# A change to a kernel

A Trainium2 kernel in raw Bass. Each change is traced through the code before it is run; then its result is given, and at the end why.

## The inputs

From the reference program:

~~~python
D_MODEL = 1024
BATCH = 1
SEQ = 512
DEPTH = 2
DEC_BATCH = 8
DEC_SEQ = 8
PAST_LEN = 256
PAGE_SIZE = 128
N_MIXERS = 2
N_A_LAYERS = (DEPTH + 1) // 2
N_B_LAYERS = DEPTH // 2
A_HEADS = 8
A_KDIM = 128
A_VDIM = 256
A_QK_WIDTH = A_HEADS * A_KDIM
A_V_WIDTH = A_HEADS * A_VDIM
A_CHUNK = 32
B_GROUPS = ((128, 1), (512, 4), (2048, 16))
B_HEADS_PER_GROUP = 4
B_HEAD_DIM = 128
B_N_HEADS = len(B_GROUPS) * B_HEADS_PER_GROUP
B_WIDTH = B_N_HEADS * B_HEAD_DIM
B_QBLOCK = 128
ROPE_THETA = 10000.0
EPS = 1e-6
kernel_name = 'hgrn2_dilated_swa_adaln_decode_step'
_drawn_inputs = setup_inputs
def setup_inputs(seed: int = 0) -> dict:
    key = jax.random.key(seed)
    ks = jax.random.split(key, 24)
    nrm = jax.random.normal
    f32 = jnp.float32
    Hg, hd = B_HEADS_PER_GROUP, B_HEAD_DIM
    return {
        'x_prompt': nrm(ks[0], (BATCH, SEQ, D_MODEL), f32),
        'x_sample': nrm(ks[1], (DEC_BATCH, DEC_SEQ, D_MODEL), f32),
        'state_hgrn': 0.5 * nrm(ks[2], (N_A_LAYERS, DEC_BATCH, A_HEADS, A_KDIM, A_VDIM), f32),
        'cache_kv_w128': nrm(ks[3], (N_B_LAYERS, DEC_BATCH, min(128, PAST_LEN), 2, Hg, hd), f32),
        'cache_kv_w512': nrm(ks[4], (N_B_LAYERS, DEC_BATCH, min(512, PAST_LEN), 2, Hg, hd), f32),
        'cache_kv_w2048': nrm(ks[5], (N_B_LAYERS, DEC_BATCH, min(2048, PAST_LEN), 2, Hg, hd), f32),
        'c_prompt': nrm(ks[6], (BATCH, D_MODEL), f32),
        'c_sample': nrm(ks[7], (DEC_BATCH, D_MODEL), f32),
        'norm_w': 1.0 + 0.01 * nrm(ks[8], (DEPTH, D_MODEL), f32),
        'ada_w': 0.5 * D_MODEL ** -0.5 * nrm(ks[9], (DEPTH, D_MODEL, 3 * D_MODEL), f32),
        'ada_b': 0.01 * nrm(ks[10], (DEPTH, 3 * D_MODEL), f32),
        'a_lower_bounds': 0.1 * nrm(ks[11], (DEPTH, A_QK_WIDTH), f32),
        'a_w_in': D_MODEL ** -0.5 * nrm(ks[12], (N_A_LAYERS, D_MODEL, 2 * A_QK_WIDTH + 2 * A_V_WIDTH), f32),
        'a_b_f': 0.1 * nrm(ks[13], (N_A_LAYERS, A_QK_WIDTH), f32),
        'a_g_norm_w': 1.0 + 0.01 * nrm(ks[14], (N_A_LAYERS, A_VDIM), f32),
        'a_w_out': A_V_WIDTH ** -0.5 * nrm(ks[15], (N_A_LAYERS, A_V_WIDTH, D_MODEL), f32),
        'b_w_in': D_MODEL ** -0.5 * nrm(ks[16], (N_B_LAYERS, D_MODEL, 4 * B_WIDTH), f32),
        'b_q_norm_w': 1.0 + 0.01 * nrm(ks[17], (N_B_LAYERS, B_HEAD_DIM), f32),
        'b_k_norm_w': 1.0 + 0.01 * nrm(ks[18], (N_B_LAYERS, B_HEAD_DIM), f32),
        'b_w_out': B_WIDTH ** -0.5 * nrm(ks[19], (N_B_LAYERS, B_WIDTH, D_MODEL), f32),
    }
def setup_inputs(seed=0):
    import zlib
    import numpy as np
    out = dict(_drawn_inputs(seed))
    spreads = {}
    factors = {'cache_kv_w128': 5.913,
     'cache_kv_w512': 8.0,
     'cache_kv_w2048': 8.0,
     'norm_w': 5.781,
     'a_g_norm_w': 8.0,
     'b_q_norm_w': 8.0,
     'b_k_norm_w': 8.0,
     'a_b_f': 3.167}
    for name, (base, spread) in spreads.items():
        noise = np.random.default_rng([zlib.crc32(name.encode()), seed]).standard_normal(out[name].shape)
        drawn = base * np.exp(spread * noise) if base else spread * noise
        out[name] = __import__('jax').numpy.asarray(drawn.astype(out[name].dtype))
    for name, factor in factors.items():
        out[name] = (out[name] * factor).astype(out[name].dtype)
    return out
~~~

## The kernel

This version passes the check below. Parts that the changes do not touch are left out, as marked.

~~~python
from contextlib import ExitStack
import numpy as np
import concourse.bass as bass
from concourse import mybir
F32 = mybir.dt.float32
F32R = mybir.dt.float32r
U8 = mybir.dt.uint8
ALU = mybir.AluOpType
ACT = mybir.ActivationFunctionType
AX_X = mybir.AxisListType.X
P = 128
D = 1024
KD = D // P
TP = 512
DB, DS = 8, 8
TS = DB * DS
T = TP + TS
HT = T // 2
HP = TP // 2
HS = HP + TS
# ... lines 21 to 29 left out
BH, BHD = 12, 128
# ... lines 31 to 40 left out
def perm(ap):
    return ap.rearrange("p (i q r) -> p r q i", q=4, r=4)
def quarters(ap):
    return ap.rearrange("p (r q i) -> p r q i", r=4, q=4)
def constants():
# ... lines 46 to 60 left out
    half = BHD // 2
    inv = (np.float32(THETA) ** (-np.arange(half, dtype=np.float32) / np.float32(half))).astype(np.float32)
# ... lines 63 to 76 left out
    for g, (window, dil) in enumerate(WINDOWS):
# ... lines 78 to 97 left out
def program(nc, I, O):
    with ExitStack() as ctx:
        def sb(name, shape, dt=F32, stack=ctx):
            return stack.enter_context(nc.sbuf_tensor(name, shape, dt))
        def sem(name):
            return ctx.enter_context(nc.semaphore(name))
# ... lines 104 to 113 left out
        ident = sb("ident", [P, P])
# ... lines 115 to 128 left out
        PJ = ctx.enter_context(nc.psum_tensor("PJ", [P, 4, 512], F32))
        X = ctx.enter_context(nc.psum_tensor("X", [P, 4, 512], F32))
        ada_banks = (X[:, 3, :], PJ[:, 3, :])
        ada_t0 = X[:, 3, 0:16 * NC_].rearrange("p (m n) -> p m n", n=NC_)
        WARM = 12
        FIRST_ADA = ((0, X[:, 2, :]), (2, PJ[:, 3, :]), (1, X[:, 2, :]), (3, X[:, 0, :]))
# ... lines 135 to 173 left out
        prow_done, os_turned = sem("prow_done"), sem("os_turned")
# ... lines 175 to 186 left out
        zeros_done = sem("zeros_done")
# ... lines 188 to 190 left out
        def cols(w, k0, nk, c0, width):
            return w[k0 * P:(k0 + nk) * P, c0:c0 + width].rearrange("(k p) c -> p k c", p=P)
        def piece(key, w, k0, nk, c0, width, freed):
            stream.append((key, cols(w, k0, nk, c0, width), nk, width, freed))
        aw, ow, adaw = I["a_w_in"][0], I["a_w_out"][0], I["ada_w"]
        count = {"split": 0, "used": 0}
        def split_piece(key, w, k0, nk, c0, width, ticket):
            count["split"] += 1
            split_no[key] = (count["split"] - 1, ticket)
            piece(key, w, k0, nk, c0, width, (raw_split, count["split"]))
        def used_piece(key, w, k0, nk, c0, width):
            count["used"] += 1
            piece(key, w, k0, nk, c0, width, (raw_used, count["used"]))
# ... lines 204 to 255 left out
        index = {x[0]: n for n, x in enumerate(stream)}
# ... lines 257 to 262 left out
        def raw_of(key):
            n = index[key]
            nk, width = stream[n][2:4]
            return raw[:, n % RAWS, 0:nk * width].rearrange("p (k c) -> p k c", k=nk)
        def parts_of(key):
            i = split_no[key][0] % SPLITS
            nk, width = stream[index[key]][2:4]
            return [w[:, i, 0:nk * width].rearrange("p (k c) -> p k c", k=nk) for w in (w_hi, w_lo)]
# ... lines 271 to 296 left out
        def pj(t, n=HT):
            return PJ[:, 2 * (t % 2):2 * (t % 2) + 2, 0:n]
        def halves(ap):
            return ap.rearrange("p (e n) -> p e n", e=2)
        def project_T(t, key, ks=range(KD), cut=HT):
# ... lines 302 to 304 left out
            for k in ks:
                for i, (a, b) in enumerate(((wh, h_hi), (wh, h_lo), (wl, h_hi))):
                    for e in range(2):
                        n0, n1 = (0, cut) if e == 0 else (cut, T)
                        last = nc.tensor.matmul(PJ[:, 2 * s + e, 0:n1 - n0], a[:, k, :], b[:, k, n0:n1],
# ... lines 310 to 317 left out
        def project_rows(t, keys, tiles, out_of, between=None):
            begin(t)
            for tile in tiles:
                for k in range(KD):
# ... lines 322 to 324 left out
                    for i, (a, b) in enumerate(passes):
# ... lines 326 to 333 left out
        def add_halves(n, src, low, out):
# ... lines 335 to 338 left out
            nc.vector.tensor_tensor(out, *parts, ALU.add).then_inc(pj_read[1], 1)
        def project_ada(n, bank):
# ... lines 341 to 343 left out
            for k in range(KD):
                q = k % 4 * 32
                last = nc.tensor.matmul(PJ[q:q + 32, bank, n % 4 * P:n % 4 * P + P], scT[:, k, :], w[:, k, :],
# ... lines 347 to 365 left out
        def turn_ada_groups(c):
            nc.tensor.wait_ge(adr_done, c + 1)
            nc.tensor.wait_ge(ada_done, c)
            for q in range(4):
                last = nc.tensor.transpose(ada_banks[c // 11][:, q * P:(q + 1) * P], adr[:, q * P:(q + 1) * P], ident[:])
            last.then_inc(adt_done, 1)
        def read_ada(layer, m0, m1, src):
            nc.vector.tensor_tensor(ada[:, layer, m0:m1, :], src,
                                    adab[:, layer, m0:m1].unsqueeze(2).to_broadcast([P, m1 - m0, NC_]),
                                    ALU.add).then_inc(ada_done, 1)
        def read_ada_chunk(chain, c):
            nc.vector.wait_ge(adt_done, c + 1)
            groups = ada_banks[c // 11].rearrange("p (m q n) -> p m n q", q=4, n=32)
            chain(nc.vector.tensor_reduce(out=adsum[:], in_=groups[:, :, 0:NC_, :], axis=AX_X, op=ALU.add))
            read_ada(c // 6, c % 6 * 4, c % 6 * 4 + 4, adsum[:])
        def make_amp(layer, k0, k1):
            nc.vector.scalar_tensor_tensor(out=amp[:, k0:k1], in0=ada[:, layer, KD + k0:KD + k1, :], scalar=1.0,
                                           in1=normw[:, layer, k0:k1].unsqueeze(2).to_broadcast([P, k1 - k0, NC_]),
                                           op0=ALU.add, op1=ALU.mult).then_inc(amp_done, 1)
        def norm_pe(sq, k):
            pe = nc.tensor
            pe.wait_ge(n_sq, KD + k + 1)
            for e in range(2):
                last = pe.matmul(X[:, e, 0:HT], ones[:], sq[:, k % 2, e * HT:(e + 1) * HT],
# ... lines 390 to 393 left out
        def norm_square(xT, sq, k):
# ... lines 395 to 397 left out
            act.activation(sq[:, k % 2, :], xT[:, k, :], ACT.Square).then_inc(n_sq, 1)
        def second_norm_act(act, chain):
            act.wait_ge(n_ms, 5 + KD)
            chain(act.activation(halves(rn1[:]), X[:, 0:2, 0:HT], ACT.Ln, bias=eps[:, 0:1], scale=1.0 / D))
            act.activation(quarters(rnp[:, 0:TP]), perm(rn1[:, 0:TP]), ACT.Exp, scale=-0.5)
# ... lines 403 to 411 left out
        def amplify(m):
# ... lines 413 to 415 left out
            dve.tensor_scalar(quarters(xa[:, m, 0:TP]), perm(xT1[:, m, 0:TP]), amp[:, m, 0:1], None, ALU.mult)
            dve.tensor_tensor(seqs(xa[:, m, TP:T]), seqs(xT1[:, m, TP:T]),
                              amp[:, m, 1:].unsqueeze(2).to_broadcast([P, DB, DS]), ALU.mult).then_inc(n_xs, 1)
        def second_norm_dve(dve):
            def scale_x(k):
                dve.tensor_tensor(xa[:, k, :], xa[:, k, :], rnp[:], ALU.mult).then_inc(n_xr, 1)
            def low(k):
                dve.wait_ge(n_hx, KD + k + 1)
                dve.scalar_tensor_tensor(out=h_lo[:, k, 0:TP], in0=xa[:, k, 0:TP], scalar=ada[:, 1, k, 0:1],
                                         in1=h_hi[:, k, 0:TP].bitcast(F32), op0=ALU.add, op1=ALU.subtract).then_inc(n_lo, 1)
# ... lines 426 to 436 left out
            dve.tensor_tensor(xs, xs, ada[:, 1, 0:KD, 1:].unsqueeze(3).to_broadcast([P, KD, DB, DS]),
                              ALU.add).then_inc(n_hs, 1)
# ... lines 439 to 444 left out
        def x_turned(k):
            return PJ[:, 2 * (k % 2), :], PJ[:, 2 * (k % 2) + 1, 0:TS]
        def first_norm_pe(n):
# ... lines 448 to 453 left out
            for e in range(2):
                last = pe.matmul(X[:, e, 0:HT], ones[:], nsq[:, slot, e * HT:(e + 1) * HT], start=(n == 0), stop=(n == 4))
            last.then_inc(n_ms, 1)
        def first_pe(pe):
            pe.wait_ge(s_x[0], 32)
            for k in range(KD):
# ... lines 460 to 464 left out
                for t in range(CH):
                    pe.transpose(rows[:, t * P:(t + 1) * P], x_row[:, t, k * P:(k + 1) * P], ident[:])
                pe.transpose(seqs, x_row[0:TS, CH, k * P:(k + 1) * P], ident[0:TS, 0:TS]).then_inc(x_t, 1)
                if k == 3:
                    pe.wait_ge(par_in, 16 * len(PARAMS))
                    pe.transpose(X[:, 2, 0:NPAR], par_rows, ident[0:NPAR, 0:NPAR]).then_inc(par_t, 1)
# ... lines 471 to 496 left out
        def first_tickets(pe, k):
            pe.wait_ge(n_hx, k + 1)
            pe.wait_ge(n_lo, k + 1)
            for t in range(2):
                pe.wait_ge(raw_split, t + 1)
                wh, wl = parts_of(("w", 0, t))
                for i, (a, b) in enumerate(((wh, h_hi), (wh, h_lo), (wl, h_hi))):
                    for e in range(2):
                        last = pe.matmul(PJ[:, 2 * t + e, 0:HT], a[:, k, :], b[:, k, e * HT:(e + 1) * HT],
# ... lines 506 to 508 left out
        def first_act(act, chain):
            act.wait_ge(ones_done, 2)
            logs_and_exps()
            for k in range(KD):
# ... lines 513 to 515 left out
                act.activation(nsq[:, k % 4, :], xT[:, k, :], ACT.Square).then_inc(n_sq, 1)
# ... lines 517 to 519 left out
            chain(act.activation(halves(rn[:]), X[:, 0:2, 0:HT], ACT.Ln, bias=eps[:, 0:1], scale=1.0 / D))
# ... lines 521 to 534 left out
        def first_dve(dve, chain):
            def scale_x(k):
                dve.tensor_tensor(oz[:, k, 0:TP], xT[:, k, 0:TP], rn[:, 0:TP], ALU.mult).then_inc(n_xr, 1)
# ... lines 538 to 541 left out
            def amplitudes(half):
                k0, k1 = 4 * half, 4 * half + 4
                dve.wait_ge(adt_done, 2 * half + 2)
                read_ada(0, k0, k1, ada_t0[:, k0:k1])
                read_ada(0, KD + k0, KD + k1, ada_t0[:, KD + k0:KD + k1])
                dve.wait_ge(ada_done, 2 * half + 2)
                make_amp(0, k0, k1)
                dve.wait_ge(amp_done, half + 1)
# ... lines 550 to 552 left out
                dve.tensor_tensor(xs, xs, by(ada[:, 0, k0:k1, 1:]), ALU.add).then_inc(n_hs, 1)
            for k in range(KD):
                dve.wait_ge(x_t, k + 1)
                rows, seqs = x_turned(k)
                dve.tensor_copy(xT[:, k, 0:TP], rows)
                dve.tensor_copy(xT[:, k, TP:T], seqs).then_inc(x_sb, 1)
# ... lines 559 to 572 left out
            chain(dve.tensor_tensor(oz[:, 0:KD, TP:T], xT[:, :, TP:T],
# ... lines 574 to 583 left out
            chain(dve.tensor_tensor(lbr[:, 0], lb[:, 0], lb[:, 1], ALU.add))
            chain(dve.reciprocal(lbr[:, 1], lbr[:, 0]))
            chain(dve.tensor_tensor(lb[:, 0], lb[:, 0], lbr[:, 1], ALU.mult))
            chain(dve.tensor_scalar(lb[:, 1], lb[:, 0], -1.0, 1.0, ALU.mult, ALU.add))
# ... lines 588 to 598 left out
        xT = sb("xT0", [P, KD, T], stack=pro)
# ... lines 600 to 622 left out
        at = sb("at", [P, CH, P], stack=st)
# ... lines 624 to 669 left out
        def act_step(act, chain, h):
# ... lines 671 to 677 left out
            def z_sigmoid(h, j):
                act.wait_ge(pj_ready, ticket_w(h, 4 + j) + 1)
                act.activation(halves(oz[:, 2 * h + j, :]), pj(j), ACT.Sigmoid).then_inc(z_sig, 1)
# ... lines 681 to 685 left out
            if new:
# ... lines 687 to 692 left out
                act.activation(halves(q_[:, b]), pj(0), ACT.Sigmoid).then_inc(q_sig, 1)
# ... lines 694 to 710 left out
            if new:
# ... lines 712 to 714 left out
                act.activation(halves(fg[:]), pj(1), ACT.Sigmoid, bias=bf[:, h:h + 1]).then_inc(pj_read[1], 1)
# ... lines 716 to 723 left out
                act.activation(v_[:, b, 0:CH, :].rearrange("p c v -> p (c v)"),
                               PJ[:, 0:2, :].rearrange("p e n -> p (e n)"), ACT.Copy).then_inc(pj_read[0], 1)
# ... lines 726 to 736 left out
            if new:
# ... lines 738 to 740 left out
                low_half(h, PJ[:, 2, 0:ADV], v_low[:])
                act.wait_ge(raw_used, 4 + 4 * h)
                act.activation(adr[:], PJ[:, 3, :], ACT.Copy).then_inc(adr_done, 1)
# ... lines 744 to 757 left out
        def dve_gram(dve, chain, g, i):
# ... lines 759 to 761 left out
            for n in range(4 if i == 3 else 0):
                src = X[0:TS, 2, n * TS:(n + 1) * TS]
                if n == 0:
                    chain(dve.tensor_tensor(ats[:], src, ident[0:TS, 0:TS], ALU.mult))
# ... lines 766 to 768 left out
            if i == 0:
                ins = dve.tensor_tensor(at[:], src, ident[:].unsqueeze(1).to_broadcast([P, CH, P]), ALU.mult)
# ... lines 771 to 793 left out
        def dve_step(dve, chain, h):
# ... lines 795 to 802 left out
            def z_gate(h, j):
                dve.wait_ge(z_sig, 2 * h + j + 1)
                dve.tensor_tensor(halves(oz[:, 2 * h + j, :]), pj(j), halves(oz[:, 2 * h + j, :]),
                                  ALU.mult).then_inc(pj_read[j], 1)
            if new:
                dve.wait_ge(q_sig, h + 1)
                dve.tensor_tensor(halves(q_[:, b]), pj(0), halves(q_[:, b]), ALU.mult).then_inc(pj_read[0], 1)
# ... lines 810 to 829 left out
            if new:
                ahead(4)
                wait_read(dve, ticket_w(h, 1))
                chain(dve.tensor_scalar(fg[:], fg[:], lb[:, 1, h:h + 1], lb[:, 0, h:h + 1], ALU.mult, ALU.add))
                if h >= 2:
                    dve.wait_ge(lv_done, XS * (h - 1))
                dve.tensor_scalar(k_[:, b], fg[:], -1.0, 1.0, ALU.mult, ALU.add).then_inc(k_done, 1)
# ... lines 837 to 848 left out
            if new:
                dve.wait_ge(g_done, h + 1)
                dve.tensor_tensor_scan(b_[:], reset[:], fg[:], 0.0, ALU.mult, ALU.add).then_inc(b_done, 1)
# ... lines 852 to 871 left out
                oz_lo(2, 4)
            if scan:
                dve.wait_ge(up_ready, g + 1)
                if g >= 1:
                    dve.wait_ge(sp_out, 16 * g)
                chain(dve.tensor_copy(sc[:, 0], X[:, 0, 0:ADV]))
                for c in range(1, CH):
                    ins = dve.scalar_tensor_tensor(out=sc[:, c], in0=sc[:, c - 1], scalar=dl[:, gb, c:c + 1],
                                                   in1=X[:, c // 2, c % 2 * ADV:(c % 2 + 1) * ADV],
                                                   op0=ALU.mult, op1=ALU.add)
                    if c < CH - 1:
                        chain(ins)
                ins.then_inc(up_read, 1)
            if new:
                dve_level(dve, h, 7)
                add_halves(h, PJ[:, 2, 0:ADV], v_low[:], v_[0:TS, b, CH, :])
                ahead(5, 6)
                z_gate(h, 0)
                ahead(7)
            def new_states(b0, ready, bank, read):
                dve.wait_ge(ready, g + 1)
                for i in range(4):
                    n = b0 + i % 2 + i // 2 * 4
                    ins = dve.scalar_tensor_tensor(out=s0[:, gb, n], in0=s0[:, gb, n],
                                                   scalar=dl[:, gb, CH + n:CH + n + 1],
                                                   in1=X[:, bank + i // 2, i % 2 * ADV:(i % 2 + 1) * ADV],
                                                   op0=ALU.mult, op1=ALU.add)
                ins.then_inc(read, 1)
            if scan:
                new_states(0, ua_ready, 2, ua_read)
            if new and h < AH - 1:
                z_gate(h, 1)
                ahead(8)
            if scan:
                new_states(2, ub_ready, 0, ub_read)
        def dve_residual(dve, chain, layer, t, m, xT, yg):
# ... lines 908 to 918 stand in the diff
            chain(dve.tensor_tensor(seqs(yg[:, s]), seqs(ys),
                                    ada[:, layer, 2 * KD + m, 1:].unsqueeze(2).to_broadcast([P, DB, DS]), ALU.mult))
            dve.tensor_tensor(xT[:, m, TP:T], xT[:, m, TP:T], yg[:, s], ALU.add).then_inc(pj_read[s], 1)
        def level_blocks(i):
            if i < 6:
                return ((0, P, 0, P),)
            L = LEVELS[i - 1]
            return tuple((x, x + L, x + L, x + 2 * L) for x in range(0, P, 2 * L))
        def pe_grams(pe, g, levels):
            b = g % 2
            for i in levels:
                pe.wait_ge(lv_done, XS * g + i)
                if i == 0:
                    pe.wait_ge(k_done, g + 1)
                    wait_read(pe, ticket_w(g, 0))
                    if g >= 1:
                        pe.wait_ge(ms_read, g)
                if i == 3 and g >= 1:
                    pe.wait_ge(fin_done, 2 * g)
                if i >= 2:
                    pe.wait_ge(gram_read, 8 * g + i - 1)
                pair = lambda n: (k_[:, b], q_[:, b]) if n == 0 else (qk[:, n - 1], qk[:, n - 1])
                left, right = pair(i)
                for n in range(4 if i == 3 else 0):
                    pe.matmul(X[0:TS, 2, n * TS:(n + 1) * TS], pair(n)[0][:, TP:T], pair(n)[1][:, TP:T],
                              start=True, stop=True)
                for c in range(CH):
                    for s0_, s1_, t0_, t1_ in level_blocks(i):
                        last = pe.matmul(X[s0_:s1_, i % 2, c * P + t0_:c * P + t1_], left[:, c * P + s0_:c * P + s1_],
                                         right[:, c * P + t0_:c * P + t1_], start=True, stop=True)
                last.then_inc(gram_ready, 1)
        def pe_states(pe, g):
            b = g % 2
            pe.wait_ge(gram_read, 8 * g + 8)
            pe.wait_ge(lv_done, XS * g + XS)
            for c in range(CH):
                pe.transpose(X[:, 3, c * P:(c + 1) * P], kh[:, c * P:(c + 1) * P], ident[:])
            pe.transpose(X[0:TS, 1, 0:P], kh[:, TP:T], ident[:]).then_inc(kt_ready, 1)
# ... lines 957 to 997 left out
        def pe_step(pe, h):
# ... lines 999 to 1018 left out
            if new:
# ... lines 1020 to 1028 left out
                project_rows(ticket_w(h, 2), keys, range(CH),
                             lambda c: PJ[:, c // 2, c % 2 * ADV:(c % 2 + 1) * ADV], between)
# ... lines 1031 to 1039 left out
            if new:
                project_rows(ticket_w(h, 3), keys, [CH], lambda c: PJ[:, 2, 0:ADV])
                project_ada(19 + 4 * h, 3)
                project_T(ticket_w(h, 4), ("w", h, 4))
            if scan:
                pe.wait_ge(os_done, g + 1)
                pe_new_states(pe, g, 0, 2, ua_ready)
            if new:
                pe.wait_ge(adr_done, 5 + h)
                if h < AH - 1:
                    project_T(ticket_w(h, 5), ("w", h, 5))
            elif scan:
                out0_units(2)
            if scan:
                pe.wait_ge(up_read, g + 1)
                pe_new_states(pe, g, 2, 0, ub_ready)
                pe.wait_ge(ua_read, g + 1)
                for j in range(2):
                    for c in range(CH):
                        out = X[:, 2 + j, c * P:(c + 1) * P]
                        last = pe.matmul(out, v_[:, g % 2, c, j * P:(j + 1) * P], at[:, c], start=True, stop=(c == 0))
                        if c:
                            last = pe.matmul(out, sc[:, c - 1, j * P:(j + 1) * P], qe[:, g % 2, c * P:(c + 1) * P],
                                             start=False, stop=True)
                last.then_inc(op_ready, 1)
        def pe_out(pe, name, m, blocks):
            layer, nk = (0, 8) if name == "out0" else (1, 6)
            t = (OUT0, OUT1)[layer] + m
            for n in blocks:
                if n % nk == 0:
                    pe.wait_ge(raw_split, split_no[(name, m, n // nk)][0] + 1)
                if n == 0:
                    begin(t)
                if m == 0:
                    pe.wait_ge(ol_done, 2 * AH * layer + n + 1)
                wh, wl = parts_of((name, m, n // nk))
# ... lines 1076 to 1083 stand in the diff
        def o_hi(n):
            return h_flat[n // 8][:, n % 8 * T:(n % 8 + 1) * T]
        def oz_hi(n0, n1):
            act = nc.scalar
            act.wait_ge(pj_ready, OUT0)
            for n in range(n0, n1):
                act.wait_ge(fin_done, n + 1)
                act.activation(o_hi(n), oz[:, n, :], ACT.Copy).then_inc(oh_done, 1)
        def oz_lo(n0, n1):
            for n in range(n0, n1):
                nc.vector.wait_ge(oh_done, n + 1)
                nc.vector.tensor_tensor(oz_low[:, n, :], oz[:, n, :], o_hi(n).bitcast(F32),
                                        ALU.subtract).then_inc(ol_done, 1)
        def split_out(split, name, m):
            for key in ((name, m, 1), (name, m + 1, 0)):
                if m and key[1] < KD:
                    split(key)
        out0_done = [0]
        def out0_units(upto):
            pe_out(nc.tensor, "out0", 0, range(out0_done[0], upto))
            out0_done[0] = max(out0_done[0], upto)
        st2 = ExitStack()
        tail = oz[:].rearrange("p a b -> p (a b)")[:, BH * T:]
        tail_at = [0]
        def in_tail(*shape):
            n = int(np.prod(shape))
            ap = tail[:, tail_at[0]:tail_at[0] + n]
            tail_at[0] += n
            assert tail_at[0] <= (2 * AH - BH) * T
            names = "abcd"[:len(shape)]
            return ap.rearrange(f"p ({' '.join(names)}) -> p {' '.join(names)}", **dict(zip(names, shape))) \
                if len(shape) > 1 else ap
        tcos = sb("tcos", [P, CH + 1, 2, BHD], stack=st2)
        tsin = sb("tsin", [P, CH + 1, 2, BHD], stack=st2)
        ra = sb("ra", [P, 2 * 2 * BHD], stack=st2)
        sq_ = sb("sq_", [P, 2 * 2 * BHD], mybir.dt.bfloat16, stack=st2)
        rb = sb("rb", [P, 2 * 2 * BHD], stack=st2)
        rows = sb("rows", [P, 2, CH + 1, 2, BHD], stack=st2)
        qkT = sb("qkT", [P, 3, 2, T], stack=st2)
        vr = sb("vr", [P, 3, CH + 1, BHD], stack=st2)
        p0_all = sb("p0", [P, CH * TP], stack=st2)
        p0 = p0_all[:, 0:2 * TP].rearrange("p (t k) -> p t k", t=CH)
        swaps = p0_all[:, 3 * TP:3 * TP + 2 * P + 8]
        p12 = sb("p12", [P, 2, CH, P], stack=st2)
        pt = sb("pt", [P, CH, TP], stack=st2)
        kvc = sb("kvc", [P, KVS, DB, BHD], stack=st2)
        kcT = sb("kcT", [P, DB, P], stack=st2)
        pz = sb("pz", [P, 4, DB, 32], stack=st2)
        m12 = sb("m12", [P, 2, P], U8, stack=st2)
        MS = 4 * P + 3 * TS
        ps_ = in_tail(MS)
        ms_ = in_tail(MS // 4).bitcast(U8)[0:TS]
        pts = in_tail(3, TS)
        qs = in_tail(DB, 32)
        prow = in_tail(3, P)
        m0 = in_tail(2 * P // 4).bitcast(U8)
        stats = in_tail(2, 3, CH)
        nm, sm = stats[:, 0], stats[:, 1]
        nat = in_tail(2, CH)
        to_rows, to_nat = swaps[:, 0:P], swaps[:, P:2 * P]
        of_r, of_t = swaps[:, 2 * P:2 * P + 4], swaps[:, 2 * P + 4:2 * P + 8]
        swap_z, swap_t, cx0 = in_tail(8 * CH), in_tail(8 * CH), in_tail(CH)
        wx, cx = (in_tail(3, CH) for _ in range(2))
        mn, den = in_tail(CH), in_tail(CH)
        nms, sms, wxs, cxs = (in_tail(3) for _ in range(4))
# ... lines 1149 to 1154 stand in the diff
        cs_raw = pt_flat[:, 1024:1024 + 2 * (CH + 1) * 64].rearrange("p (s t c) -> p s t c", s=2, t=CH + 1)
        qkw = pt_flat[:, 512:512 + 2 * BHD].rearrange("p (s c) -> p s c", s=2)
        vt0 = pt_flat[:, 0:T]
        pt0 = pt_flat[:, 2 * TP:4 * TP].rearrange("p (s k) -> p s k", s=CH)
        masks_raw = p0_all
        n0, n12 = 2 * P, 2 * P
        masks = ((m0, masks_raw[:, 0:n0], I["c_mask0"]),
                 (m12[:].rearrange("p g k -> p (g k)"), masks_raw[:, n0:n0 + n12], I["c_mask12"]),
                 (ms_, masks_raw[0:TS, n0 + n12:n0 + n12 + MS], I["c_masks"]))
        xpark1 = nc.dram_tensor("xpark1", (P, KD * T), F32, kind="Internal").ap()
        st3 = ExitStack()
        xT2 = sb("xT2", [P, KD, T], stack=st3)
        yg2 = sb("yg2", [P, 2, TS], stack=st3)
        yr = sb("yr", [P, 2, CH + 1, P], stack=st3)
        st3.close()
        SCALE = BHD ** -0.5
        CACHES = ("cache_kv_w128", "cache_kv_w512", "cache_kv_w512", "cache_kv_w2048")
        TILE_AT = (0, TP - 320, TP - 192, TP)
        SEG = (0, 192, 512, MS)
        GROUP_OF = (0, 1, 1, 2)
        kv_total, kv_count = [], [0] * KVS
        def kv_tile(j, i):
            return (8 * j + i) % KVS
        def kv_load(sp, j, i):
            m, n, side = 8 * j + i, i % 4, i // 4
            if m == 0:
                sp.wait_ge(n_hx, 2 * KD + 1)
                sp.wait_ge(n_lo, 2 * KD + 1)
            if m >= KVS:
                jj, ii = divmod(m - KVS, 8)
                sp.wait_ge(*((kc_t, 4 * jj + ii + 1) if ii < 4 else (vc_used, jj + 1)))
            slot = m % KVS
            src = I[CACHES[n]][0, :, :, side, j, :].rearrange("b k c -> k b c")
            if n == 3:
                parts = [(kvc[16 * x:16 * x + 16, slot], src[x:PAST:16]) for x in range(DS)]
            else:
# ... lines 1191 to 1217 left out
        after = {}
# ... lines 1219 to 1234 left out
        def chunk_in(j, g, c):
# ... lines 1236 to 1238 left out
            elif j == 0 and g == 0:
                out = PJ[:, 2 * c:2 * c + 2, 0:256]
            else:
                out = PJ[:, bank, :].rearrange("p (t f) -> p t f", t=2)
            return out.rearrange("p t (s c) -> p t s c", s=2)
        def seq_rows(j, g):
            return X[:, 2, 0:256] if j == 0 and g == 0 else PJ[:, 2, 0:256]
# ... lines 1246 to 1293 left out
        def rope_pool(pool, j, g, c):
# ... lines 1295 to 1308 left out
            nc.gpsimd.tensor_tensor(out, out, ra[0:p, 0:n * 256], ALU.add).then_inc(rows_done, 1)
        def rows_k(pe, j, t, tile, kk, first):
            key = ("a", j, t + kk)
            pe.wait_ge(raw_split, split_no[key][0] + 1)
            for k in range(4):
                passes = row_passes(tile, 4 * kk + k, *parts_of(key))
                for i, (a, b) in enumerate(passes):
                    last = pe.matmul(PJ[:, tile // 2, tile % 2 * 256:tile % 2 * 256 + 256], a, b[:, k, :],
                                     start=(first and k == 0 and i == 0),
# ... lines 1318 to 1328 left out
        def pe_first_rows(pe):
# ... lines 1330 to 1332 left out
            def product(out, tile, k):
                passes = row_passes(tile, k, *parts[k // 4])
                for i, (a, b) in enumerate(passes):
# ... lines 1336 to 1338 left out
            for k in range(KD):
# ... lines 1340 to 1343 left out
                for tile in range(CH):
                    last = product(PJ[:, tile, 0:256], tile, k)
# ... lines 1346 to 1365 left out
        def pe_v0_rows(pe, j):
            wait_read(pe, ticket_a(j, 8))
            pe.wait_ge(s_mask, 3 * j + 1)
            for t in range(CH):
                pe.transpose(X[:, 0, t * P:(t + 1) * P], vt0[:, t * P:(t + 1) * P], ident[:])
            pe.transpose(X[0:TS, 1, 0:P], vt0[:, TP:T], ident[:]).then_inc(v0_t, 1)
        def pe_qkt(pe, j, g):
# ... lines 1373 to 1382 left out
            for s in range(2):
                for t in range(CH):
                    pe.transpose(X[:, s, t * P:(t + 1) * P], rows[:, w % 2, t, s, :], ident[:])
                last = pe.transpose(X[:, 2, s * TS:(s + 1) * TS], rows[0:TS, w % 2, CH, s, :], ident[0:TS, 0:TS])
# ... lines 1387 to 1404 left out
        def pe_kt(pe, j, n):
# ... lines 1406 to 1412 left out
            for b in range(DB):
                last = pe.transpose(X[:, b // 4, b % 4 * P:(b % 4 + 1) * P], kvc[:, kv_tile(j, n), b, :], ident[:])
            last.then_inc(kc_t, 1)
        def s_rows(g):
            return (PJ[0:TS, 3, 0:192], X[0:TS, 3, 0:320], X[0:TS, 2, 0:192])[g]
# ... lines 1418 to 1420 left out
        def pe_st(pe, j, n):
# ... lines 1422 to 1429 left out
            out = (PJ[:, 3], X[:, 3], X[:, 3], X[:, 2])[n]
# ... lines 1431 to 1449 left out
        def pe_pt0(pe, a):
            pe.wait_ge(p_scaled, 2 * a + 2)
            pe.wait_ge(kc_read, 4 * a + 4)
            for s in range(CH):
                for n in range(2 if s < CH - 1 else 1):
                    last = pe.transpose(X[:, s // 2, (s % 2 * 2 + n) * P:(s % 2 * 2 + n + 1) * P],
                                        p0[:, s + n, (1 - n) * P:(2 - n) * P], ident[:])
            last.then_inc(pt_ready, 1)
        def pe_pt12(pe, a, j):
# ... lines 1459 to 1462 left out
            for g in range(2):
                for r in range(CH):
                    last = pe.transpose(X[:, g, r * P:(r + 1) * P], p12[:, g, r, :], ident[:])
            last.then_inc(pt_ready, 1)
        def pe_pts(pe, a, j):
# ... lines 1468 to 1470 left out
            for n in range(4):
                pe.transpose(X[:, 2, n * TS:(n + 1) * TS], ps_[0:TS, TILE_AT[n]:TILE_AT[n] + P], ident[0:TS, 0:TS])
            for g in range(3):
                c0 = SEG[g + 1] - TS
                last = pe.transpose(X[0:TS, 2, (4 + g) * TS:(5 + g) * TS], ps_[0:TS, c0:c0 + TS], ident[0:TS, 0:TS])
            last.then_inc(pts_ready, 1)
        def pe_m(pe, a, g):
            if g == 0:
                pe.wait_ge(pt_read, 2 * a + 1)
                pe.wait_ge(ss_mask, 3 * a + 3)
                for t in range(CH):
                    for s in range(max(t - 1, 0), t + 1):
                        last = pe.matmul(X[:, 3, t * P:(t + 1) * P], vr[:, 0, s, :], pt0[:, s, (t - s) * P:(t - s + 1) * P],
                                         start=(s == max(t - 1, 0)), stop=(s == t))
            else:
                pe.wait_ge(pt_read, 2 * a + 2)
                pe.wait_ge(o_read, 3 * a + g)
                for r in range(CH):
                    last = pe.matmul(X[:, 3, r * P:(r + 1) * P], vr[:, g, r, :], pt[:, g - 1, r * P:(r + 1) * P],
                                     start=True, stop=True)
            last.then_inc(o_ready, 1)
        def pe_ms(pe, a, j):
            pe.wait_ge(pts_read, a + 1)
            if j < GH:
                pe.wait_ge(qkt_read, 3 * j + 3)
            for i in range(4, 8):
                pe.wait_ge(kv_in[kv_tile(a, i)], kv_value(a, i))
            for tiles in ((0, 3), (1, 2)):
                for half, n in enumerate(tiles):
                    if n != 2:
                        g, r = GROUP_OF[n], slice(TS * half, TS * half + TS)
                        pe.matmul(X[r, 2, g * P:(g + 1) * P], pts[0:TS, g, :], vr[0:TS, g, CH, :], start=True, stop=False)
                for i in range(4):
                    for half, n in enumerate(tiles):
                        g = GROUP_OF[n]
                        for x in range(2):
                            r0 = TS * half + 32 * x
                            last = pe.matmul(X[r0:r0 + 32, 2, g * P:(g + 1) * P], own(pz[:, n], 4 * x + i),
                                             kvc[:, kv_tile(a, 4 + n), 4 * x + i, :], start=(n == 2 and i == 0), stop=(i == 3))
# ... lines 1510 to 1518 stand in the diff
            for k in range(12 if j < GH - 1 else 8):
                if k == 9:
                    pe.wait_ge(ss_mask, 3 * j + 1)
                if j == 0 and k < 2:
                    if k == 0:
                        pe_first_rows(pe)
                elif k < 8 and k % 2 == 0:
                    pe_rows_01(pe, j, k)
                elif k < 8:
                    pe_rows_23s(pe, j, k - 1)
                else:
                    project_T(ticket_a(j, k), ("a", j, k), cut=HP if k == 8 else HT)
                if old:
                    if k == 0:
                        pe_st(pe, a, 3)
                        pe_swap(pe, 2 * a + 1, 0)
                    if k == 2:
                        pe_pt0(pe, a)
                    if k == 4:
                        pe_m(pe, a, 0)
                        pe_pt12(pe, a, j)
                        pe_pts(pe, a, j)
                    if k == 6:
                        pe_m(pe, a, 1)
                if k in (3, 5, 7):
                    pe_qkt(pe, j, (3, 5, 7).index(k))
                if old and k == 7:
                    pe_m(pe, a, 2)
                    pe_ms(pe, a, j)
                if k == 7:
                    pe_kt(pe, j, 0)
                if old and k == 7:
                    pe_turn(pe, a)
                if k == 8:
                    pe_st(pe, j, 0)
                    pe_s0(pe, j)
# ... lines 1555 to 1565 left out
        def pe_last(pe):
            j = GH - 1
            tickets = {k: (ticket_a(j, k), ("a", j, k)) for k in range(8, 12)}
            project_T(*tickets[8], cut=HP)
# ... lines 1570 to 1600 left out
        def act_attention(act, chain, j):
            a, old = j - 1, j > 0
            def qkt(g):
# ... lines 1604 to 1607 left out
                if g == 0:
                    for s in range(2):
                        act.activation(perm(qkT[:, 0, s, 0:TP]), quarters(X[:, s, :]), ACT.Copy)
# ... lines 1611 to 1614 left out
            def rows_out(a):
                act.wait_ge(vc_used, a + 1)
                act.activation(prow.rearrange("p g c -> p (g c)"), X[:, 2, 0:3 * P], ACT.Copy).then_inc(prow_done, 1)
# ... lines 1618 to 1644 left out
            def z_sigmoid(k):
                act.wait_ge(pj_ready, ticket_a(j, k) + 1)
                act.activation(halves(oz[:, (k - 9) * GH + j, :]), pj(k), ACT.Sigmoid).then_inc(za_sig, 1)
            def vt0_out():
# ... lines 1649 to 1651 left out
                for e in range(2):
                    act.activation(perm(vt0[:, 0:TP])[:, 2 * e:2 * e + 2],
                                   PJ[:, e, 0:HP].rearrange("p (r q i) -> p r q i", r=2, q=4), ACT.Copy)
                act.activation(vt0[:, TP:T], PJ[:, 1, HP:HS], ACT.Copy).then_inc(pj_read[0], 1)
# ... lines 1656 to 1665 left out
            def pts_out(a):
                act.wait_ge(pts_ready, a + 1)
                act.wait_ge(zeros_done, 2)
# ... lines 1669 to 1677 left out
            for k in range(12 if j < GH - 1 else 8):
# ... lines 1679 to 1682 left out
                elif 7 <= k <= 8:
                    if k == 7:
# ... lines 1685 to 1689 left out
                        for g in range(2):
                            ins = act.activation(vr[:, 1 + g, 0:CH, :], PJ[:, 0:2, :].rearrange(
# ... lines 1692 to 1695 left out
                        low_half(AH + 4 * j + 3, PJ[:, 2, 0:256], seq_sum)
# ... lines 1697 to 1764 left out
        def dve_attention(dve, chain, j):
            a, old = j - 1, j > 0
            def mask(g):
# ... lines 1768 to 1771 left out
                if g == 0:
                    for t0, t1, c0 in ((0, 1, P), (1, CH, 0)):
                        ins = dve.scalar_tensor_tensor(
                            out=p0[:, t0:t1, c0:], in0=m0[:, c0:].unsqueeze(1).to_broadcast([P, t1 - t0, 2 * P - c0]),
                            scalar=NEG, in1=X[:, t0:t1, c0:2 * P], op0=ALU.mult, op1=ALU.add)
                    parts = ((nat[:, 0, 0:1], p0[:, 0:1, P:]), (nat[:, 0, 1:CH], p0[:, 1:CH, :]))
                else:
                    x = p12[:, g - 1]
                    parts = ((nm[:, g], x),)
                    ins = dve.scalar_tensor_tensor(
                        out=x, in0=m12[:, g - 1, :].unsqueeze(1).to_broadcast([P, CH, P]), scalar=NEG,
                        in1=X[:, 1 + g, :].rearrange("p (r k) -> p r k", k=P), op0=ALU.mult, op1=ALU.add)
# ... lines 1784 to 1790 left out
            def mask_s(jj, g):
# ... lines 1792 to 1797 left out
                dve.scalar_tensor_tensor(out=x, in0=ms_[:, c0:c1], scalar=NEG, in1=s_rows(g),
                                         op0=ALU.mult, op1=ALU.add).then_inc(ss_mask, 1)
# ... lines 1800 to 1807 left out
            def factors(n, w, s, c, d):
                chain(dve.tensor_tensor(c, w, s, ALU.mult))
                chain(dve.tensor_tensor(d, c[:, 0], c[:, 1], ALU.add))
                chain(dve.tensor_tensor(d, d, c[:, 2], ALU.add))
                chain(dve.reciprocal(d, d))
                chain(dve.tensor_tensor(c, w, d.unsqueeze(1).to_broadcast([n, 3, d.shape[1]]), ALU.mult))
            def gate_o(a, g):
                dve.wait_ge(o_ready, 3 * a + g + 1)
                z, o = oz[:, g * GH + a, 0:TP], X[:, 3, :]
                if g == 0:
                    z, o = quarters(z), perm(o)
                dve.tensor_tensor(z, z, o, ALU.mult).then_inc(o_read, 1)
            def z_gate(k):
                dve.wait_ge(za_sig, 3 * j + k - 8)
                z = halves(oz[:, (k - 9) * GH + j, :])
# ... lines 1823 to 1840 left out
            def stats_out():
# ... lines 1842 to 1847 left out
                chain(dve.tensor_reduce(out=stats[:, :, 0, :].rearrange("p s r -> p r s"),
                                        in_=swap_t.rearrange("p (r s t) -> p r s t", r=4, s=2), axis=AX_X, op=ALU.add))
            def scale_p0(a):
# ... lines 1851 to 1856 left out
                chain(dve.tensor_reduce(out=cx0, in_=picked, axis=AX_X, op=ALU.add))
# ... lines 1858 to 1883 left out
            for k in range(12 if j < GH - 1 else 8):
# ... lines 1885 to 1890 left out
                elif k == 7:
                    add_halves(AH + 4 * j + 3, PJ[:, 2, 0:256], seq_sum, vr[0:TS, 1:3, CH, :])
# ... lines 1893 to 1974 left out
        def pe_y(pe, m):
# ... lines 1976 to 1979 left out
            for t in range(CH):
                pe.transpose(X[:, bank, t * P:(t + 1) * P], xT2[:, m, t * P:(t + 1) * P], ident[:])
            pe.transpose(X[0:TS, bank + 1, 0:P], xT2[:, m, TP:T], ident[:]).then_inc(y_t, 1)
# ... lines 1983 to 1998 left out
        def _(sp):
            x_tiles = I["x_prompt"][0].rearrange("(t p) f -> p t f", p=P)
            sp.dma_start(ident[:], I["c_ident"]).then_inc(s_ident, 16)
# ... lines 2002 to 2010 left out
            for n, (key, src, nk, width, freed) in enumerate(stream):
# ... lines 2012 to 2018 left out
                if loads_of(src) == 2:
                    for x in range(2):
                        half = (dst[:, :, x * P:(x + 1) * P], src[:, :, x, :]) if width > P else (
                            dst[:, 3 * x:3 * x + 3, :], src[:, x])
                        sp.dma_start(*half).then_inc(raw_in[n % RAWS], 16)
                else:
                    sp.dma_start(dst, src).then_inc(raw_in[n % RAWS], 16)
                if key == ("w", 0, 2):
                    sp.wait_ge(x_sb, KD)
                    sp.dma_start(xpark, xT[:].rearrange("p k t -> p (k t)")).then_inc(parked, 16)
# ... lines 2029 to 2047 left out
                if key == ("a", 0, 2):
                    wait_read(sp, OUT0 + 6)
                    wait_read(sp, OUT0 + 7)
                    sp.dma_start(xpark1, xT1[:].rearrange("p k t -> p (k t)")).then_inc(parked1, 16)
                for what, args in after.get(n, ()):
                    what(sp, *args)
                if key == ("out1", 1, 1):
                    sp.wait_ge(os1_read, GH)
                    sp.wait_ge(k_out[0], 80 * 6)
                    sp.wait_ge(k_out[1], 80 * 6)
                    sp.wait_ge(v_out, 192 * GH)
                    sp.dma_start(xT2[:].rearrange("p k t -> p (k t)"), xpark1).then_inc(unparked1, 16)
            for x in range(2):
                sp.wait_ge(y_out[x], 32 * (KD // 2))
        @block.gpsimd
        def _(pool):
            nc.gpsimd.memset(ones[:], 1.0).then_inc(ones_done, 1)
            nc.gpsimd.memset(eps[:], EPS).then_inc(ones_done, 1)
            nc.gpsimd.memset(scT[:], 0.0).then_inc(ones_done, 1)
            for n in range(3):
                s = n % 2 * 2
                pool.wait_ge(n_sq, 2 * n + 2)
                nc.gpsimd.tensor_tensor(nsq[:, s], nsq[:, s], nsq[:, s + 1], ALU.add).then_inc(sq_sum, 1)
            pool.wait_ge(n_ms, 5)
            nc.gpsimd.memset(qz[:], 0.0).then_inc(ones_done, 1)
            pool.wait_ge(ones_done, 4)
            pool.wait_ge(parked, 16)
            nc.gpsimd.tensor_tensor(twice[:], ident[:, 0:TS], ident[:, TS:P], ALU.add).then_inc(ones_done, 1)
            for h in range(AH + 1):
                if h < AH:
                    pool_scan(pool, h)
                if 1 <= h <= AH - 2:
                    pool.wait_ge(sq_done, h)
                    nc.gpsimd.tensor_tensor(sq0[:, 0], sq0[:, 0], sq0[:, 1], ALU.add).then_inc(sum_done, 1)
            pool.wait_ge(n_lo, 2 * KD + 1)
            pool.wait_ge(n_hx, 2 * KD + 1)
# ... lines 2084 to 2089 stand in the diff
                for g in range(3):
                    for c in range(3):
                        rope_pool(pool, j, g, c)
                for g in range(3):
                    pool.wait_ge(qkt_read, 3 * j + g + 1)
                    if j or g:
                        pool.wait_ge(st_ready, 4 * j + (0, 1, 3)[g])
                    nc.gpsimd.tensor_copy(qs[:, :, 0:DS], qkT[:, g, 0, TP:T].rearrange("p (b t) -> p b t", b=DB)).then_inc(qs_done, 1)
        @block.scalar
        def _(act):
            chain = Count(act, act_ch)
            act.dma_start(c_row[0:1, :], I["c_prompt"]).then_inc(s_c, 16)
            act.dma_start(c_row[1:NC_, :], I["c_sample"]).then_inc(s_c, 16)
            act.wait_ge(s_c, 32)
            act.activation(c_sg[:], c_row[:], ACT.Sigmoid).then_inc(c_sig, 1)
            row = 0
            for name, n in PARAMS:
                act.dma_start(par_rows[row:row + n, :], I[name].rearrange("l (m p) -> (l m) p", p=P)).then_inc(par_in, 16)
                row += n
            act.dma_start(fold[:], I["c_fold"]).then_inc(s_fold, 16)
            first_act(act, chain)
            split_hi(("w", 0, 2))
            for h in range(AH + 2):
                act_step(act, chain, h)
            logs_and_exps()
            for m in range(KD):
                split_out(split_hi, "out0", m)
                if m == KD - 1:
                    split_hi(("a", 0, 0))
                wait_read(act, OUT0 + m)
                norm_square(xT1, nsq1, m)
            second_norm_act(act, chain)
            act.wait_ge(parked1, 16)
            for j in range(GH):
                act_attention(act, chain, j)
            for m in range(KD):
# ... lines 2126 to 2168 left out
        def _(pe):
# ... lines 2170 to 2174 left out
            for k in range(KD):
                last = pe.transpose(X[:, 3, k * NC_:(k + 1) * NC_], c_sg[:, k * P:(k + 1) * P], ident[0:NC_, 0:NC_])
# ... lines 2177 to 2208 left out
    arrays, I, O = {}, {}, {}
# ... lines 2210 to 2213 left out
        I[name] = nc.dram_tensor(f"in_{name}_dram", a.shape, mybir.dt.from_np(a.dtype), kind="ExternalInput").ap()
# ... lines 2215 to 2219 left out
~~~

## The check

Each version is built for the chip and then run in the instruction-level simulator with its race detector on. The run must end, and the outputs must be finite and agree with the reference within bounds. A version can fail by a data race, a semaphore race, a deadlock, NaN or inf, wrong values, a read of memory that it has not written, or a refusal by the build. The simulator fills memory that was never written with NaN and refuses most reads of bytes that still belong to an earlier tile.

## Change 1, to the kernel above

~~~diff
--- before.py
+++ after.py
@@ -908,11 +908,14 @@
             s = t % 2
             dve.wait_ge(pj_ready, t + 1)
             gate = ada[:, layer, 2 * KD + m, 0:1]
-            y, ys, x = PJ[:, 2 * s:2 * s + 2, 0:HP], PJ[:, 2 * s + 1, HP:HS], xT[:, m, 0:TP]
-            pairs = [(y, halves(x))]
+            y, y1, x = PJ[:, 2 * s, 0:HT], PJ[:, 2 * s + 1, 0:TP - HT], xT[:, m, 0:TP]
+            ys = PJ[:, 2 * s + 1, TP - HT:HT]
+            pairs = [(y, x[:, 0:HT]), (y1, x[:, HT:TP])]
             if layer:
-                y = y.rearrange("p e (r q i) -> p e r q i", r=2, q=4)
-                pairs = [(y[:, r // 2, r % 2], perm(x)[:, r]) for r in range(4)]
+                row = lambda ap: ap.rearrange("p (q i) -> p q i", i=32)
+                pairs = [(row(y[:, 0:P]), perm(x)[:, 0]), (row(y[:, P:2 * P]), perm(x)[:, 1]),
+                         (row(y[:, 2 * P:HT]), perm(x)[:, 2, 0:1]), (row(y1[:, 0:P - 32]), perm(x)[:, 2, 1:4]),
+                         (row(y1[:, P - 32:TP - HT]), perm(x)[:, 3])]
             for y, x in pairs:
                 dve.scalar_tensor_tensor(out=x, in0=y, scalar=gate, in1=x, op0=ALU.mult, op1=ALU.add)
             seqs = lambda ap: ap.rearrange("p (b t) -> p b t", b=DB)
@@ -1076,8 +1079,8 @@
                 blk = n if layer == 0 else n % 3 * GH + n // 3
                 lo = oz_low[:, blk, :]
                 for i, (a, b) in enumerate(((wh, o_hi(n)), (wh, lo), (wl, o_hi(n)))):
-                    for e, (x, z) in enumerate(((0, HP), (HP, T))):
-                        last = pe.matmul(PJ[:, 2 * (t % 2) + e, 0:z - x], a[:, n % nk, :], b[:, x:z],
+                    for e in range(2):
+                        last = pe.matmul(PJ[:, 2 * (t % 2) + e, 0:HT], a[:, n % nk, :], b[:, e * HT:(e + 1) * HT],
                                          start=(n == 0 and i == 0), stop=(n == 2 * nk - 1 and i == 2))
             if blocks and blocks[-1] == 2 * nk - 1:
                 last.then_inc(pj_ready, 1)
@@ -1149,6 +1152,7 @@
         mns, dens = in_tail(1), in_tail(1)
         ssum, rr = in_tail(2, 4), in_tail(2, 4)
         seq_sum = in_tail(2 * P)[0:TS]
+        both = in_tail(TS)
         st2.close()
         xa = kvc[:].rearrange("p s b c -> p (s b c)")[:, 0:KD * T].rearrange("p (k t) -> p k t", k=KD)
         pt_flat = pt[:].rearrange("p r k -> p (r k)")
@@ -1510,9 +1514,10 @@
             last.then_inc(vc_used, 1)
         def pe_turn(pe, a):
             pe.wait_ge(prow_done, a + 1)
-            for g, first, half in ((0, True, 0), (1, True, 0), (1, False, 1), (2, True, 1)):
-                last = pe.matmul(X[:, 2, g * TS:(g + 1) * TS], prow[:, g, :], ident[:, TS * half:TS * half + TS],
-                                 start=first, stop=(g != 1 or not first))
+            pe.transpose(X[:, 2, 0:TS], prow[0:TS, 0, :], ident[0:TS, 0:TS])
+            pe.wait_ge(zeros_done, 3)
+            pe.matmul(X[:, 2, TS:2 * TS], prow[:, 1, :], both, start=True, stop=True)
+            last = pe.transpose(X[:, 2, 2 * TS:3 * TS], prow[TS:P, 2, :], ident[TS:P, TS:P])
             last.then_inc(os_turned, 1)
         def pe_attention(pe, j):
             a, old = j - 1, j > 0
@@ -2084,6 +2089,7 @@
             pool.wait_ge(parked1, 16)
             nc.gpsimd.memset(qs, 0.0).then_inc(zeros_done, 1)
             nc.gpsimd.memset(pz[:], 0.0).then_inc(zeros_done, 1)
+            nc.gpsimd.tensor_tensor(both, ident[:, 0:TS], ident[:, TS:P], ALU.add).then_inc(zeros_done, 1)
             pool.wait_ge(zeros_done, 1)
             pool.wait_ge(tab_done, 1)
             for j in range(GH):
~~~

### Trace

1. The diff by hunk.
 - `dve_residual`: the views of `PJ` banks 2s and 2s+1 are cut at HT instead of HP, and layer 1 gets five row views where it had four.
 - `pe_out`: both matmuls of a pass now write `0:HT` of their bank and read `b[:, e*HT:(e+1)*HT]`.
 - Tail allocation: `both = in_tail(TS)`.
 - `pe_turn`: four identity matmuls into `X` bank 2 become a transpose, a matmul with `both` and a transpose, with a wait for `zeros_done` 3.
 - Pool: a `tensor_tensor` fills `both` and increments `zeros_done`.

2. Do the producer's columns agree with the reader's? T=576, HT=288, HP=256, TP=512. For e=0 bank 2s holds tokens 0..287. For e=1 bank 2s+1 holds tokens 288..575, so its columns 0..223 are tokens 288..511 and 224..287 are the 64 sample tokens. The reader has `y` = 0:288, `y1` = 0:224 and `ys` = 224:288. Layer 0 pairs them with `x[:, 0:288]` and `x[:, 288:512]`, widths 288 and 224. They agree. A 288-column fp32 output is 1152 bytes, inside one 2 KiB bank.

3. Does layer 1 still undo the permutation? The column order is (r q i) with i=32, so column = 128r+32q+i.
 - `y[:, 0:128]` is r=0 and goes to `perm(x)[:, 0]`, shape [128,4,32].
 - `y[:, 128:256]` is r=1.
 - `y[:, 256:288]` is r=2, q=0, and goes to `perm(x)[:, 2, 0:1]`, shape [128,1,32].
 - `y1[:, 0:96]` is tokens 288..383, r=2 and q=1..3, and goes to `[:, 2, 1:4]`.
 - `y1[:, 96:224]` is tokens 384..511, r=3.
 The `row` helper gives q=1, 3 or 4 as needed. The sum of widths is 128+128+32+96+128=512, and no element of x is updated twice. All five list entries are built before the loop rebinds `y` and `x`, so the rebinding does no harm.

4. Are the new bytes in bank 2s, columns 256..287, guarded? `begin(t)` precedes the first matmul, and `pj_read[s]` is still incremented by the last DVE instruction of `dve_residual`, after `wait_ge(pj_ready, t + 1)`. The body of `begin` is left out, but earlier tickets on the same pair (`pj(t)` with 288 columns per bank, row tiles with 512) already depend on whole-bank release. The five updates come before that increment on DVE, which the Trainium skill's PSUM page calls a strict FIFO queue. The `start` flag falls on n=0, i=0 for each e, each in its own bank, so neither half clears the other's bits. For m=0 the `ol_done` wait comes before both halves, so moving 32 tokens from one half to the other needs no new wait.

5. Does `both` fit the tail? The limit is (16-12)*576=2304 elements. Running sum: `ps_` 704, `ms_` 176 gives 880, `pts` 192 gives 1072, `qs` 256 gives 1328, `prow` 384 gives 1712, `m0` 64 gives 1776, `stats` 24 gives 1800, `nat` 8 gives 1808, the two swaps and `cx0` 68 gives 1876, `wx, cx` 24 gives 1900, `mn, den` 8 gives 1908, four of three gives 1920, two singles 1922, `ssum, rr` 16 gives 1938, `seq_sum` 256 gives 2194, `both` 64 gives 2258. The assertion holds with 46 elements spare.

6. Can Pool write `both` while `oz` block 15 is still being read? Tail columns 2194..2257 lie in that block. Its readers include `oz_hi` on ACT and `oz_lo` on DVE. Pool first waits for `n_lo` 17, `n_hx` 17 and `parked1` 16, and the layer-1 norm behind those counts needs the out0 residuals, hence `oh_done` and `ol_done` for all 16 blocks. Later gate blocks are `(k-9)*GH + j`, at most 11, so nothing printed overwrites `both`.

7. Is the new Pool instruction legal? Output and both inputs are SBUF fp32, [128,64] each, with no PSUM operand. `ident` was loaded at the start and the same sum already feeds `twice`. The neighbouring memsets touch `qs` and `pz`, which are disjoint.

8. Does the third increment spoil a wait on `zeros_done`? The increments are 1 for `qs`, 2 for `pz`, 3 for `both`, all from Pool. Each Q7 core takes its instructions in order and a completion needs all eight, so count 2 still means `pz` is written. `wait_ge(zeros_done, 2)` in `pts_out` and Pool's own wait for 1 keep their meaning. PE's wait for 3 follows from instructions before Pool's `tab_done` wait, so no cycle passes through PE here.

9. Does `pe_turn` give the same values? Formerly g=0 gave the transpose of prow rows 0..63, g=1 the sum of both row halves, g=2 that of rows 64..127. Now the first transpose reads [64,128] with a 64×64 identity and gives [128,64]. `both` has ones at (c,c) and (64+c,c), so the matmul gives prow[c]+prow[64+c] for g=1. `ident[64:128, 64:128]` is an identity block with the same start partition as `prow[TS:P, 2, :]`, and start 64 is one of the allowed row positions. Destination columns 0:64, 64:128 and 128:192 are unchanged.

10. Could row tiles collide in `X` bank 2? The skill's PSUM page warns of two TensorE writes from different row tiles into one bank. The transposes use rows 0..63 and 64..127, but the matmul between them contracts all 128 rows, so it shares row groups with each and stands between them in issue order; MATMULs start and complete in program order. The two half-array transposes are never adjacent. This is the least comfortable point, yet the middle instruction separates them.

11. Do cleared bits hurt? Every output in `pe_turn` is complete in one instruction, so a clear by the next one loses no partial sum. `prow_done` still guards the overwrite of bank 2, and `os_turned` sits on the last transpose. Rows 64..127 of g=0 and 0..63 of g=2 are no longer read in `pe_turn`.

12. Weighing. Column maps, tail space, semaphore counts and transposed values agree. The riskiest new access is the transpose from partitions 64..127 into bank 2, closed by the full-height matmul before it; next is PE's read of `both`, closed by `pe.wait_ge(zeros_done, 3)`. The forecast is a pass, with the remaining doubt on omitted lines.

Verdict before the run: it passes the check (chance of passing: 88 in 100).

### Result

The version failed with a data race.

~~~text
PsumBankConflict: PSUM bank conflict (core 0): PE WRITE(X) and the earlier PE WRITE(X) both use PSUM bank 6, partitions 0-31, and nothing orders them: the earlier instruction is PE instruction #5620 and engine PE is only synchronized with PE instructions through #5611. PSUM collision: two Tensor Engine matmuls from different row tiles (stationary operands at SBUF partitions 0 and 64, tiling mode 64x128) write the same PSUM bank quadrant (partitions 0-127 and 0-127) without ordering. The PE array runs different row tiles of one tiling mode concurrently; on trn2 this is NRT error 1004 (PSUM_COLLISION) at 4 or more fp32 columns per matmul and silently wrong sums at 1-2 columns.
Prior Instruction I-11807 :  PE Matmult wait:S[prow_done]>=1 out=[dt.float32@X_set+1024:[[2048, 128], [1, 64]]] in=[dt.float32@ident_set:[[128, 64], [1, 64]], dt.float32@oz_set+8240:[[9216, 64], [1, 128]]] start_tensor_calc=True stop_tensor_calc=True is_transpose=True tile_size=(64, 128) tile_position=(0, 0) 
Current Instruction I-11810 :  PE Matmult out=[dt.float32@X_set+1152:[[2048, 128], [1, 64]]] in=[dt.float32@ident_set+8256:[[128, 64], [1, 64]], dt.float32@oz_set+598320:[[9216, 64], [1, 128]]] start_tensor_calc=True stop_tensor_calc=True is_transpose=True tile_size=(64, 128) tile_position=(64, 0)  update:S[os_turned]++1
~~~

## Trying a fix

The message names two PE writes in `pe_turn`, both to `X` bank 6, which is `X[:, 2]`. I-11807 is the transpose of `prow[0:TS, 0, :]` at tile position (0, 0); I-11810 is that of `prow[TS:P, 2, :]` at (64, 0). Both have tile size (64, 128), and their outputs, all 128 partitions, share every quadrant. PE is synchronized only through #5611, before #5620. Step 10 took the `both` matmul as the separator, but it supplies queue order and no wait. The changed g=2 line set this off. A repair can keep two row tiles out of one bank, or put a semaphore wait or an explicit drain between them. A full-height matmul with `ident[:, TS:P]` selects the same rows and needs no new semaphore. No other printed transpose reads a stationary operand starting at partition 64.

~~~diff
--- before.py
+++ after.py
@@ -1518,5 +1518,5 @@
             pe.wait_ge(zeros_done, 3)
             pe.matmul(X[:, 2, TS:2 * TS], prow[:, 1, :], both, start=True, stop=True)
-            last = pe.transpose(X[:, 2, 2 * TS:3 * TS], prow[TS:P, 2, :], ident[TS:P, TS:P])
+            last = pe.matmul(X[:, 2, 2 * TS:3 * TS], prow[:, 2, :], ident[:, TS:P], start=True, stop=True)
             last.then_inc(os_turned, 1)
         def pe_attention(pe, j):
~~~

Only the g=0 transpose still uses a 64-row tile, so no second row tile meets it in bank 6. The new matmul reads rows 0..63 of g=2 again; `pe_pts` writes finite values to those columns, and `ident[:, TS:P]` multiplies them by zero, as before the change. Semaphore counts and tail space stay the same. What remains is a fault that the early stop hid, most likely in the layer-1 residual or omitted lines. Chance of passing: 88 in 100.

The patched version passed the check.

The pass confirms that the full-height g=2 matmul cures the reported conflict; the patched version was not run on a chip. It gives up the half-height g=2 transpose, so rows 0..63 of `prow` are read for g=2 again. The forecast's "Only the g=0 transpose still uses a 64-row tile" holds within `pe_turn`; `pe_qkt` and `pe_pts` also have such tiles, all starting at partition 0.

## Why change 1 failed

The rule that decides the case is in the message and on the Trainium skill's PSUM page: different row tiles may not write one bank at the same time, and software must order them. Disjoint columns do not help. Before the change all four matmuls in `pe_turn` read `prow[:, g, :]` over 128 partitions, so there were no two row tiles to order.

The page measured error 1004 for different row tiles of one tiling mode at 4 or more columns, and these write 64. The simulator run does not show whether the full-height matmul between them keeps them apart on silicon.

The trace in hindsight. Step 10 went wrong. It found the exact pair, then closed it with "the middle instruction separates them". Two things were assumed: that a full-array matmul between two row tiles counts as ordering, and that "MATMULs start and complete in program order" keeps two writers out of a bank in the same cycle. The Trainium skill's tensor-engine page shows row tiles in flight together about 4 ns apart although they end in order. The only wait that `pe_turn` has between the two transposes is for `zeros_done`, which Pool increments without depending on the first transpose. That was enough to withhold the closure.

Step 9 accepted start 64 as an allowed row position, true as to legality, without drawing that it makes a second row tile. Step 12 repeated the closure. The sum in step 5 (2258 of 2304) and the column maps in steps 2 and 3 hold, and the patched version keeps those lines and passes.

To carry over. When full-height PE operations are narrowed to slices in different row tiles, such as those at partitions 0 and 64, check whether their outputs share a PSUM bank and quadrant. If so, and both run in one tiling mode, look for a semaphore wait, direct or through another engine, or an explicit drain, that holds the second until the first has completed, since neither PE program order nor a full-height matmul in between satisfies the checker.
